# A change to a kernel

A Trainium2 kernel in Tile for eight cores. Each change is traced through the code before it is run; then its result is given, and at the end why.

## The reference

~~~python
import jax, jax.numpy as jnp
from jax import lax
import numpy as np
D_MODEL = 1024
BATCH = 1
SEQ = 1024
DEPTH = 1
N_MIXERS = 2
N_META = 16
FOX_HEADS = 16
FOX_HEAD_DIM = D_MODEL // FOX_HEADS
FOX_Q_BLOCK = 128
HGRN_EXPAND = 128
HGRN_HEADS = D_MODEL // HGRN_EXPAND
HGRN_DK = HGRN_EXPAND
HGRN_DV = D_MODEL // HGRN_HEADS
HGRN_CHUNK = 64
FFN_HIDDEN = -(-8 * D_MODEL // (3 * 256)) * 256
N_FOX = (DEPTH + N_MIXERS - 1) // N_MIXERS
N_HGRN = DEPTH // N_MIXERS
EPS = 1e-6
kernel_name = "fox_hgrn2_interleaved_meta_trunk"
def rms_norm(x, gain):
    xf = x.astype(jnp.float32)
    y = xf * lax.rsqrt(jnp.mean(xf * xf, axis=-1, keepdims=True) + EPS)
    return (y * gain.astype(jnp.float32)).astype(x.dtype)
def _fox_attend(q_blk, c_q, pos_q, k, v, c_k, pos_k):
    s = jnp.einsum('bhqd,bhkd->bhqk', q_blk, k).astype(jnp.float32) * (FOX_HEAD_DIM ** -0.5)
    s = s + (c_q[..., :, None] - c_k[..., None, :])
    s = jnp.where(pos_k[None, :] <= pos_q[:, None], s, -jnp.inf)
    p = jax.nn.softmax(s, axis=-1)
    return jnp.einsum('bhqk,bhkd->bhqd', p, v.astype(jnp.float32))
def fox_mixer(h, w_in, b_f, q_gain, k_gain, w_out):
    B, L, D = h.shape
    n_blk = (L - N_META) // FOX_Q_BLOCK
    proj = h @ w_in
    q, k, v, gate, f_logit = jnp.split(proj, [D, 2 * D, 3 * D, 4 * D], axis=-1)
    q = rms_norm(q.reshape(B, L, FOX_HEADS, FOX_HEAD_DIM), q_gain)
    k = rms_norm(k.reshape(B, L, FOX_HEADS, FOX_HEAD_DIM), k_gain)
    v = v.reshape(B, L, FOX_HEADS, FOX_HEAD_DIM)
    log_f = jax.nn.log_sigmoid(f_logit.astype(jnp.float32) + b_f.astype(jnp.float32))
    c = jnp.cumsum(log_f, axis=1).transpose(0, 2, 1)
    q, k, v = (t.transpose(0, 2, 1, 3) for t in (q, k, v))
    pos = jnp.arange(L)
    o_meta = _fox_attend(q[:, :, :N_META], c[:, :, :N_META], pos[:N_META],
                         k[:, :, :N_META], v[:, :, :N_META], c[:, :, :N_META], pos[:N_META])
    qb = q[:, :, N_META:].reshape(B, FOX_HEADS, n_blk, FOX_Q_BLOCK, FOX_HEAD_DIM).transpose(2, 0, 1, 3, 4)
    cb = c[:, :, N_META:].reshape(B, FOX_HEADS, n_blk, FOX_Q_BLOCK).transpose(2, 0, 1, 3)
    pb = pos[N_META:].reshape(n_blk, FOX_Q_BLOCK)
    o_real = lax.map(lambda a: _fox_attend(a[0], a[1], a[2], k, v, c, pos), (qb, cb, pb))
    o_real = o_real.transpose(1, 2, 0, 3, 4).reshape(B, FOX_HEADS, L - N_META, FOX_HEAD_DIM)
    o = jnp.concatenate([o_meta, o_real], axis=2).transpose(0, 2, 1, 3).reshape(B, L, D)
    o = o * jax.nn.sigmoid(gate.astype(jnp.float32))
    return (o.astype(h.dtype) @ w_out).astype(h.dtype)
def _hgrn_chunk(S, inp):
    q, k, v, g = inp
    C = q.shape[2]
    b = jnp.cumsum(g, axis=2)
    causal = jnp.tril(jnp.ones((C, C), dtype=bool))
    diff = b[:, :, :, None, :] - b[:, :, None, :, :]
    decay = jnp.exp(jnp.where(causal[..., None], diff, -jnp.inf))
    attn = jnp.einsum('bhtd,bhsd,bhtsd->bhts', q, k, decay)
    o = jnp.einsum('bhts,bhsv->bhtv', attn, v) + jnp.einsum('bhtd,bhdv->bhtv', q * jnp.exp(b), S)
    b_last = b[:, :, -1:, :]
    S_new = jnp.exp(b_last[:, :, 0, :])[..., None] * S + jnp.einsum(
        'bhsd,bhsv->bhdv', k * jnp.exp(b_last - b), v)
    return S_new, o
def hgrn2_mixer(h, w_in, lb, g_gain, w_out):
    B, L, D = h.shape
    n_chunk = (L - N_META) // HGRN_CHUNK
    proj = h @ w_in
    q, f_logit, i, g_out = jnp.split(proj, 4, axis=-1)
    z = f_logit.astype(jnp.float32)
    lbf = lb.astype(jnp.float32)
    log_f = jnp.logaddexp(jnp.log(lbf), jnp.log1p(-lbf) + jax.nn.log_sigmoid(z))
    k = (1.0 - lbf) * jax.nn.sigmoid(-z)
    q = jax.nn.silu(q.astype(jnp.float32))
    v = i.astype(jnp.float32)
    heads = lambda t, d: t.reshape(B, L, HGRN_HEADS, d).transpose(0, 2, 1, 3)
    q, k, log_f, v = heads(q, HGRN_DK), heads(k, HGRN_DK), heads(log_f, HGRN_DK), heads(v, HGRN_DV)
    S0 = jnp.zeros((B, HGRN_HEADS, HGRN_DK, HGRN_DV), jnp.float32)
    S_meta, o_meta = _hgrn_chunk(S0, (q[:, :, :N_META], k[:, :, :N_META], v[:, :, :N_META], log_f[:, :, :N_META]))
    chunks = lambda t: t[:, :, N_META:].reshape(B, HGRN_HEADS, n_chunk, HGRN_CHUNK, t.shape[-1]).transpose(2, 0, 1, 3, 4)
    _, o_real = lax.scan(_hgrn_chunk, S_meta, (chunks(q), chunks(k), chunks(v), chunks(log_f)))
    o_real = o_real.transpose(1, 2, 0, 3, 4).reshape(B, HGRN_HEADS, L - N_META, HGRN_DV)
    o = jnp.concatenate([o_meta, o_real], axis=2).transpose(0, 2, 1, 3)
    o = rms_norm(o, g_gain) * jax.nn.silu(g_out.astype(jnp.float32).reshape(B, L, HGRN_HEADS, HGRN_DV))
    return (o.reshape(B, L, D).astype(h.dtype) @ w_out).astype(h.dtype)
def swiglu(h, w_in, w_out):
    gate, up = jnp.split(h @ w_in, 2, axis=-1)
    return ((jax.nn.silu(gate) * up) @ w_out).astype(h.dtype)
def setup_float32(seed: int = 0) -> dict:
    key = jax.random.key(0)
    ks = jax.random.split(key, 18)
    D = D_MODEL
    nrm = lambda k, shape, fan: jax.random.normal(k, shape, jnp.float32) * fan ** -0.5
    gain = lambda k, shape: 1.0 + 0.02 * jax.random.normal(k, shape, jnp.float32)
    return {
        "x": jax.random.normal(ks[0], (BATCH, SEQ, D), jnp.float32),
        "meta_tokens": jax.random.normal(ks[1], (N_META, D), jnp.float32),
        "attn_norm": gain(ks[2], (DEPTH, D)),
        "ffn_norm": gain(ks[3], (DEPTH, D)),
        "final_norm": gain(ks[4], (D,)),
        "fox_w_in": nrm(ks[5], (N_FOX, D, 4 * D + FOX_HEADS), D),
        "fox_b_f": jax.random.uniform(ks[6], (N_FOX, FOX_HEADS), jnp.float32, 1.0, 4.0),
        "fox_q_norm": gain(ks[7], (N_FOX, FOX_HEAD_DIM)),
        "fox_k_norm": gain(ks[8], (N_FOX, FOX_HEAD_DIM)),
        "fox_w_out": nrm(ks[9], (N_FOX, D, D), D),
        "hgrn_w_in": nrm(ks[10], (N_HGRN, D, 4 * D), D),
        "hgrn_lower_bounds": 0.1 * jax.random.normal(ks[11], (DEPTH, D), jnp.float32),
        "hgrn_g_norm": gain(ks[12], (N_HGRN, HGRN_DV)),
        "hgrn_w_out": nrm(ks[13], (N_HGRN, D, D), D),
        "ffn_w_in": nrm(ks[14], (DEPTH, D, 2 * FFN_HIDDEN), D),
        "ffn_w_out": nrm(ks[15], (DEPTH, FFN_HIDDEN, D), FFN_HIDDEN),
    }
def reference_float32(x, meta_tokens, attn_norm, ffn_norm, final_norm, fox_w_in, fox_b_f, fox_q_norm,
              fox_k_norm, fox_w_out, hgrn_w_in, hgrn_lower_bounds, hgrn_g_norm, hgrn_w_out,
              ffn_w_in, ffn_w_out):
    B = x.shape[0]
    meta = jnp.broadcast_to(meta_tokens[None].astype(x.dtype), (B, N_META, D_MODEL))
    h = jnp.concatenate([meta, x], axis=1)
    lb_soft = jax.nn.softmax(hgrn_lower_bounds.astype(jnp.float32), axis=0)
    lower_bounds = jnp.cumsum(lb_soft, axis=0) - lb_soft[0]
    for i in range(DEPTH):
        hn = rms_norm(h, attn_norm[i])
        j = i // N_MIXERS
        if i % N_MIXERS == 0:
            h = h + fox_mixer(hn, fox_w_in[j], fox_b_f[j], fox_q_norm[j], fox_k_norm[j], fox_w_out[j])
        else:
            h = h + hgrn2_mixer(hn, hgrn_w_in[j], lower_bounds[i], hgrn_g_norm[j], hgrn_w_out[j])
        h = h + swiglu(rms_norm(h, ffn_norm[i]), ffn_w_in[i], ffn_w_out[i])
    h = rms_norm(h, final_norm)
    return h[:, N_META:]
_drawn_inputs = setup_float32
def setup_float32(seed=0):
    import zlib
    import numpy as np
    out = dict(_drawn_inputs(seed))
    spreads = {}
    factors = {'meta_tokens': 3.561,
     'attn_norm': 8.0,
     'ffn_norm': 4.117,
     'final_norm': 2.873,
     'fox_q_norm': 8.0,
     'fox_k_norm': 8.0}
    for name, (base, spread) in spreads.items():
        noise = np.random.default_rng([zlib.crc32(name.encode()), seed]).standard_normal(out[name].shape)
        drawn = base * np.exp(spread * noise) if base else spread * noise
        out[name] = __import__('jax').numpy.asarray(drawn.astype(out[name].dtype))
    for name, factor in factors.items():
        out[name] = (out[name] * factor).astype(out[name].dtype)
    return out
def setup_inputs():
    return {k: jnp.asarray(v).astype(jnp.bfloat16) for k, v in setup_float32(0).items()}
def reference(**inputs):
    out = reference_float32(**{k: v.astype(jnp.float32) for k, v in inputs.items()})
    return jax.tree.map(lambda v: v.astype(jnp.bfloat16), out)
~~~

## The kernel

This version passes the check below. Parts that the changes do not touch are left out, as marked.

~~~python
import concourse.bass as bass
import concourse.tile as tile
from concourse import mybir
from concourse.kernels.custom_comms.operand import DstId, remote_transfer
from concourse.libnrt import PhysicalAddress, get_dma_mask_from_physical, logical_to_physical_core_id
BF, F16, F32 = mybir.dt.bfloat16, mybir.dt.float16, mybir.dt.float32
ACT = mybir.ActivationFunctionType
ALU = mybir.AluOpType
AX = mybir.AxisListType
D = 1024
KT = 8
NT = 8
HID = 2816
HB = 22
# ... lines 15 to 20 stand in the diff
    nc = tc.nc
    pid = nc.sync.partition_id()
    x = ins["x"][0]
    meta = ins["meta_tokens"]
    w_in = ins["fox_w_in"][0]
    out = outs[0][0]
    cpool = tc.sbuf_pool(name="const", bufs=1)
    work = tc.sbuf_pool(name="work", bufs=2)
    pp = tc.psum_pool(name="psum", bufs=1)
# ... lines 30 to 62 stand in the diff
        wfi, wfo, wo = {}, [], []
        def load_wfi(b):
            if b < 20:
                for a, o in enumerate((0, HID)):
                    t = cp.tile([128, KT, 512], BF, name="w8", tag="w8", bufs=16)
                    nc.sync.dma_start(out=t[:], in_=wfi_src[:, :, o + b * 128:o + b * 128 + 512])
                    for j in range(4):
                        wfi[a, b + j] = (t, j * 128)
                return
            t = cp.tile([128, KT, 512], BF, name="w8", tag="w8", bufs=16)
            for a, o in enumerate((0, HID)):
                nc.sync.dma_start(out=t[:, :, a * 256:(a + 1) * 256], in_=wfi_src[:, :, o + 20 * 128:o + 22 * 128])
                for j in range(2):
                    wfi[a, 20 + j] = (t, a * 256 + j * 128)
        def load_rows(src, lst, b, e):
# ... lines 78 to 87 stand in the diff
        xown = cp.tile([128, D], BF, name="xown")
        nc.sync.dma_start(out=xown[:], in_=x[bass.ds(pid * 128, 128), :])
        gffn = cp.tile([128, D], BF, name="gffn")
        nc.sync.dma_start(out=gffn[:], in_=ins["ffn_norm"][0:1, :].broadcast_to([128, D]))
        for b in range(4, HB, 4):
            load_wfi(b)
        gfin = cp.tile([128, D], BF, name="gfin")
# ... lines 95 to 105 stand in the diff
        nc.gpsimd.memset(neg_f[:], -1.0 / CS)
        upper = cp.tile([128, 128], F32, name="upper")
        nc.gpsimd.affine_select(out=upper[:], in_=neg_f[:], pattern=[[1, 128]], compare_op=ALU.is_ge,
                                fill=0.0, base=0, channel_multiplier=-1)
        zero_f = cp.tile([128, 128], F32, name="zero_f")
        nc.gpsimd.memset(zero_f[:], 0.0)
# ... lines 112 to 127 stand in the diff
        logf = cp.tile([128, 2, 9], F32, name="logf")
        pre = cp.tile([128, 2, 10], F32, name="pre")
        nc.vector.memset(pre[:, :, 0], 0.0)
        cneg = cp.tile([128, 2, 9], F32, name="cneg")
        vaug = cp.tile([128, 9, 130], BF, name="vaug")
        nc.vector.memset(vaug[:, :, 64:65], 1.0)
        qk = cp.tile([128, 9, 4, 72], F16, name="qk")
        nc.gpsimd.memset(qk[:, :, 0:2, 64:66], 0.0)
        nc.gpsimd.memset(qk[:, :, 0:2, 66:69], CS)
        nc.gpsimd.memset(qk[:, :, 2:4, 64:66], CS)
        kgain = cp.tile([128, 1], F32, name="kgain")
        nc.gpsimd.memset(kgain[:], 1.0)
        wg = cp.tile([128, KT, 514], F16, name="wg", tag="wg_hy")
        def gains(dst):
# ... lines 142 to 217 stand in the diff
            la = wk.tile([128, 2, 5], F32, name="la", tag="la", bufs=2)
            nc.scalar.activation(out=la[:, :, 0:n], in_=z, func=ACT.Abs)
            nc.scalar.activation(out=la[:, :, 0:n], in_=la[:, :, 0:n], func=ACT.Exp, scale=-1.0)
            nc.scalar.activation(out=la[:, :, 0:n], in_=la[:, :, 0:n], func=ACT.Ln, bias=1.0)
            nc.vector.scalar_tensor_tensor(out=logf[:, :, lo:i + 1], in0=z, scalar=0.0, in1=la[:, :, 0:n], op0=ALU.min, op1=ALU.subtract)
            for h in range(2):
                nc.vector.tensor_tensor_scan(out=pre[:, h, lo + 1:i + 2], data0=ones_f[:, 0:n], data1=logf[:, h, lo:i + 1],
                                             initial=pre[:, h, lo:lo + 1], op0=ALU.mult, op1=ALU.add)
        def a_cumsum(lo, i):
            pc = bank()
            pcv = pc[:, 0:18].rearrange("p (h a) -> p h a", h=2)[:, :, lo:i + 1]
            nc.tensor.matmul(pcv, lhsT=upper[:], rhs=logf[:, :, lo:i + 1], start=True, stop=False)
            nc.tensor.matmul(pcv, lhsT=neg_f[:], rhs=pre[:, :, lo:i + 1], start=False, stop=True)
            kc = [qk[:, lo:i + 1, 2:4, 66 + lv].rearrange("p a h -> p h a") for lv in range(3)]
            cn = cneg[:, :, lo:i + 1]
            nc.vector.tensor_copy(kc[0], pcv)
            nc.vector.tensor_tensor(out=kc[1], in0=pcv, in1=kc[0], op=ALU.subtract)
            nc.vector.tensor_tensor(out=cn, in0=pcv, in1=kc[0], op=ALU.subtract)
            nc.vector.tensor_tensor(out=kc[2], in0=cn, in1=kc[1], op=ALU.subtract)
        def a_kTm():
            nc.vector.scalar_tensor_tensor(out=kgain[0:64, :], in0=gqk[:, 0:1], scalar=0.125, in1=gqk[:, 1:2], op0=ALU.mult, op1=ALU.mult)
            pt = bank(F16)
            for h in range(2):
                nc.tensor.transpose(pt[0:NA, h * 16:(h + 1) * 16], qk[0:16, 0, 2 + h, 0:NA], ident[0:16, 0:16])
            nc.vector.tensor_scalar(out=kTm[0:NA].rearrange("p h t -> p (h t)"), in0=pt[0:NA, 0:32], scalar1=kgain[0:NA, :], scalar2=None, op0=ALU.mult)
        def a_qT(g, h):
# ... lines 244 to 261 stand in the diff
                nc.tensor.matmul(pm[:, j * 16:(j + 1) * 16], lhsT=qT[h][:, i * 128:(i + 1) * 128], rhs=kTm[:, h, :], start=True, stop=True)
            nc.vector.reduce_max(mx[:, 0:nt, 0], pm[:, 0:nt * 16].rearrange("p (j k) -> p j k", k=16), axis=AX.X)
            yield
            for j in range(nt):
                i = t0 + j
                n = (i + 1) * 128
                lq = qT[h][:, i * 128:(i + 1) * 128]
                for a in range(0, n, 512):
                    e = min(n, a + 512)
                    b = bank()
                    nc.tensor.matmul(b[:, 0:e - a], lhsT=lq, rhs=kT[h][:, a:e], start=True, stop=e != n)
                    if e == n:
# ... lines 274 to 289 stand in the diff
            po = bank(F32, "po", 2)
            pov = po[:].rearrange("p (i n) -> p i n", n=128)
            qc = qT[h][:, t0 * 128:t0 * 128 + W]
            n_left = [nt + t0 * nt + nt * (nt + 1) // 2]
            def pv(parts):
                for (j, w, q0, off) in parts:
                    kp = w.shape[0]
                    for i4 in range(q0 // 128, nt):
                        n_left[0] -= 1
                        nc.tensor.matmul(pov[:, i4, 0:65], lhsT=w[:, off + i4 * 128 - q0:off + i4 * 128 - q0 + 128],
# ... lines 300 to 306 stand in the diff
            per = 512 // W
            groups = [tuple(range(j, j + per)) for j in range(0, t0, per)]
            groups += [(t0,), (t0 + 1, t0 + 3), (t0 + 2,)] if nt == 4 else [(t0, t0 + 1)]
# ... lines 310 to 326 stand in the diff
                yield
            for t in todo:
                pv(t)
# ... lines 330 to 336 stand in the diff
                nc.vector.scalar_tensor_tensor(out=obuf[:, i, 64 * h:64 * h + 64], in0=pov[:, i4, d0:d0 + 64], scalar=rd[:, i4:i4 + 1],
                                               in1=sig[:, i, 64 * h:64 * h + 64], op0=ALU.mult, op1=ALU.mult)
            yield
        def o_transpose(c):
# ... lines 341 to 416 stand in the diff
            inc = cc.remote_dma_broadcast_einops(orow[:], oT[:].rearrange("p (s t) -> p s t", s=8), remote_sem=recv, rearrange="R p S t -> S p R t")
            cc.wait_inc(recv, inc, acquire=[orow[:]])
        hy = cp.tile([128, 2, 2, 512], F32, name="hy", tag="wg_hy")
        h1, y = hy[:, 0], hy[:, 1]
        hg = cp.tile([128, 2, 512], BF, name="hg", tag="qT0")
        hfT = cp.tile([128, KT, 128], F16, name="hfT", tag="qT1")
        ss2 = cp.tile([128, 4], F32, name="ss2")
        rr = cp.tile([128, 4], F32, name="rr")
        def square(src, k):
            jk = wk.tile([128, 512], BF, name="jk2", tag="jk2", bufs=1)
            nc.scalar.activation(out=jk[:, 0:src.shape[1]], in_=src, func=ACT.Square, accum_out=ss2[:, k:k + 1])
        def fold(k, init):
            nc.vector.tensor_scalar(out=rr[:, k:k + 1], in0=ss2[:, k:k + 1], scalar1=1.0 / D, scalar2=init, op0=ALU.mult, op1=ALU.add)
# ... lines 430 to 432 left out
        with tc.manual_schedule(engines={mybir.EngineType.PE, mybir.EngineType.DVE, mybir.EngineType.Activation}):
            busy(16)
            for a in range(2):
                b = bank()
                for kt in range(KT):
                    nc.tensor.matmul(b[:], lhsT=orow[:, kt, :], rhs=wo[kt][0][:, wo[kt][1], a * 512:(a + 1) * 512], start=(kt == 0), stop=(kt == KT - 1))
                nc.vector.tensor_tensor(out=h1[:, a, :], in0=b[:], in1=xown[:, a * 512:(a + 1) * 512], op=ALU.add)
                square(h1[:, a, :], a)
                if a == 0:
                    nc.scalar.preload_act_table(ACT.Sqrt)
                    fold(0, EPS)
                nc.vector.tensor_tensor(out=hg[:, a, :], in0=h1[:, a, :], in1=gffn[:, a * 512:(a + 1) * 512], op=ALU.mult)
            busy(20)
            fold(1, rr[:, 0:1])
            root(1)
            diag = wk.tile([128, 128], F16, name="diag", tag="diag", bufs=1)
            nc.vector.tensor_scalar(out=diag[:], in0=ident[:], scalar1=rr[:, 1:2], scalar2=None, op0=ALU.mult)
            for a in range(2):
                b = bank()
                for j in range(4):
                    nc.tensor.matmul(b[:, j * 128:(j + 1) * 128], lhsT=hg[:, a, j * 128:(j + 1) * 128], rhs=diag[:], start=True, stop=True)
                bv = b[:].rearrange("p (k t) -> p k t", t=128)
                if a:
                    nc.scalar.copy(hfT[:, 4:8, :], bv)
                else:
                    nc.vector.tensor_copy(hfT[:, 0:4, :], bv)
            busy(4)
            act = cp.tile([128, HB, 128], BF, name="act", tag="wraw_act")
            for b0 in range(0, HB, 4):
                n = min(4, HB - b0)
                b = (bank(), bank())
                for j in range(n):
                    for a, o in enumerate((0, HID)):
# ... lines 466 to 472 stand in the diff
            nc.scalar.preload_act_table(ACT.Sqrt)
            yv, hv = y.rearrange("p a n -> p (a n)"), h1.rearrange("p a n -> p (a n)")
            yo = cp.tile([128, 1024], BF, name="yo", tag="kT0")
            cols = ((0, 512), (512, 896), (896, 1024))
            for k, (n0, n1) in enumerate(cols):
                b = bank()
                for k_ in range(HB):
                    nc.tensor.matmul(b[:, 0:n1 - n0], lhsT=act[:, k_, :], rhs=wfo[k_][0][:, wfo[k_][1], n0:n1], start=(k_ == 0), stop=(k_ == HB - 1))
                nc.vector.tensor_tensor(out=yv[:, n0:n1], in0=b[:, 0:n1 - n0], in1=hv[:, n0:n1], op=ALU.add)
                square(yv[:, n0:n1], k)
                nc.vector.tensor_tensor(out=hv[:, n0:n1], in0=yv[:, n0:n1], in1=gfin[:, n0:n1], op=ALU.mult)
                fold(k, rr[:, k - 1:k] if k else EPS)
            root(2)
            for q in (2, 3):
                nc.vector.tensor_scalar(out=yo[:, q * 256:q * 256 + 256], in0=hv[:, q * 256:q * 256 + 256], scalar1=rr[:, 2:3], scalar2=None, op0=ALU.mult)
                q -= 2
                nc.scalar.activation(out=yo[:, q * 256:q * 256 + 256], in_=hv[:, q * 256:q * 256 + 256], func=ACT.Copy, scale=rr[:, 2:3])
        every = [cp.tile([128, 8, 512], BF, name="w8", tag="w8", bufs=16) for _ in range(2)]
        part = [every[q // 2][:, :, (q % 2) * 256:(q % 2) * 256 + 256] for q in range(4)]
        order = (2, 0, 3, 1)
        with tc.collective(replica_groups=[list(range(8))], shared_outs=[e[:] for e in every], sems=4) as cc:
            for arm in tc.SwitchCoreId([mybir.EngineType.Pool], n=256):
# ... lines 495 to 498 left out
                for q in order:
                    cc.remote_dma_fused([remote_transfer(
                        dst_ids=[DstId(rid=pa.rid, pnc=pa.pnc)], dma_engine_mask=mask[rank], remote_sem=cc.sems[q].sem,
                        src=yo[:, q * 256:q * 256 + 256], dst=part[q][:, rank, :])])
# ... lines 503 to 505 left out
        with tc.If(pid == 0):
            for q in order:
                nc.sync.dma_start(out=out.rearrange("(r p) f -> p r f", p=128)[:, :, q * 256:q * 256 + 256], in_=part[q])
~~~

## The check

Each version is built for the chip and then run in the instruction-level simulator with its race detector on. The run must end, and the outputs must be finite and agree with the reference within bounds. A version can fail by a data race, a semaphore race, a deadlock, NaN or inf, wrong values, a read of memory that it has not written, or a refusal by the build. The simulator fills memory that was never written with NaN and refuses most reads of bytes that still belong to an earlier tile. Tile gives a tile its slot at its first write; tiles of one tag take their slots in the order in which the code first writes them, while other ready work may be reordered; a deadlock over slots is found when the kernel is built. The race detector takes semaphore waits and drains, with what follows from them, as order. Queue order serves between TensorE's matmuls and transposes, except in the row-tile case below; on another engine it does not order a compute instruction's write after an earlier compute instruction's read, whatever the distance. It also counts as data races, when nothing orders them, two engines on one PSUM bank and 32-partition quadrant, reads included; two matmuls from different row tiles of one tiling mode into one bank and quadrant; and two Pool instructions in which different Q7 cores both read or both write the same 16 partitions, the cores being counted from each operand's start partition. A wait on an engine's compute instruction covers its earlier compute instructions. Most reads of SBUF or PSUM bytes last written under another tensor's name are refused, padding included.

## Change 1, to the kernel above

~~~diff
--- before.py
+++ after.py
@@ -15,6 +15,19 @@
 EPS = 1e-6
 NA = 69
 CS = 16.0
+ORDER = """
+S2 Z0 S0 Z1 G W1a R0 S1 R2 Z2 Z3 W1b W1c W1d Z4 S4 Z5 S3 Z6 R1 Q2 W2a W2b Z7 R3 W2c W2d N2 R4 Q1 Q4 Q3 V3 S5 V1 N1 Q0 N4
+S7 S6 V4 R5 N3 V2 N0 R7 R6 L0 Q7 q01 S8 V6 C0 R8 g0 Q5 N7 M Q6 Q8 K01 V5 N6 V7 N8 N5 V8 b_0 b_1 b_2 b_3 L1 q10 b_4 K00
+q00 q11 c_0 b_5 C1 a_0 a_1 a_2 b_6 a_3 K10 a_4 e_0 B_0 B_1 c_1 B_2 a_5 K11 c_2 c_3 B_3 c_4 a_6 c_5 c_6 B_4 B_5 A_0 g1
+c_7 c_8 d_0 c_9 A_1 e_1 e_2 A_2 B_6 e_3 c_10 A_3 e_4 C_0 d_1 C_1 A_4 C_2 C_3 d_2 A_5 C_4 e_5 C_5 d_3 C_6 d_4 e_6 A_6 C_7
+E_0 E_1 d_5 C_8 E_2 E_3 d_6 C_9 E_4 D_0 C_10 D_1 E_5 D_2 D_3 O0 E_6 E_7 D_4 D_5 D_6 O1
+"""
+ENGINES = """
+S0=ACT S1=DVE V1=ACT S2=DVE V2=DVE S3=ACT V3=ACT S4=DVE V4=DVE S5=DVE V5=DVE S6=ACT V6=ACT S7=ACT V7=DVE S8=ACT V8=ACT
+w1_0=ACT w1_1=ACT w1_2=DVE w1_3=ACT w1_4=POOL w1_5=DVE w1_6=ACT w1_7=DVE w2_0=ACT w2_1=ACT w2_2=ACT w2_3=POOL w2_4=DVE
+w2_5=DVE w2_6=DVE w2_7=DVE K00=ACT q00=ACT K01=ACT q01=DVE K10=ACT q10=ACT K11=ACT q11=ACT ma=ACT mb=ACT mc=ACT md=DVE
+me=ACT O0=DVE O1=DVE V0=DVE
+"""
 def input_shard_spec():
     return {}
 def kernel(tc, ins, outs):
@@ -30,33 +43,34 @@
     with cpool as cp, work as wk, pp as ps:
         def bank(dt=F32, tag="bk", bufs=6):
             return ps.tile([128, 512 if dt == F32 else 1024], dt, name=tag, tag=tag, bufs=bufs)
-        xg = [cp.tile([128, 4, D], BF, name="w8", tag="w8", bufs=16) for _ in range(2)]
-        xt = [xg[i // 4][:, i % 4, :] for i in range(NT)]
-        def load_x(eng, i, n):
-            eng.dma_start(out=xg[i // 4][:, i % 4:i % 4 + n, :],
-                          in_=x[i * 128:(i + n) * 128, :].rearrange("(j p) d -> p j d", p=128))
-        load_x(nc.scalar, 0, 2)
+        hT = [cp.tile([128, KT, 512], BF, name="w8", tag="w8", bufs=16) for _ in range(2)]
+        hTm = cp.tile([128, KT, 16], BF, name="hTm")
+        def load_xT(eng, t):
+            eng.dma_start_transpose(out=hT[t // 2][:, :, (t % 2) * 256:(t % 2) * 256 + 256], in_=x[t * 256:(t + 1) * 256, :])
+        load_xT(nc.scalar, 0)
+        nc.scalar.dma_start_transpose(out=hTm[:], in_=meta[:, :])
         g12 = cp.tile([8, 128], BF, name="g12")
         nc.scalar.dma_start(out=g12[:], in_=ins["attn_norm"][0].rearrange("(kt p) -> kt p", p=128))
-        xm = cp.tile([16, D], BF, name="xm")
-        nc.scalar.dma_start(out=xm[:], in_=meta[:, :])
-        gqk = cp.tile([64, 2], BF, name="gqk")
-        nc.gpsimd.dma_start(out=gqk[:, 0:1], in_=ins["fox_q_norm"][0].rearrange("(p o) -> p o", o=1))
-        nc.gpsimd.dma_start(out=gqk[:, 1:2], in_=ins["fox_k_norm"][0].rearrange("(p o) -> p o", o=1))
         nc.scalar.preload_act_table_set("natural_log_exp_and_others")
         wraw = cp.tile([128, KT, 514], BF, name="wraw", tag="wraw_act")
         w_src = w_in[:, 0:4 * D].rearrange("(kt p) (s c) -> p kt s c", p=128, s=4)
-        for s in range(4):
-            nc.sync.dma_start(out=wraw[:, :, s * 128:(s + 1) * 128],
-                              in_=w_src[:, :, s, bass.ds(pid * 128, 128)])
-        load_x(nc.sync, 2, 2)
+        def load_w(s, c0):
+            nc.sync.dma_start(out=wraw[:, :, c0:c0 + 128], in_=w_src[:, :, s, bass.ds(pid * 128, 128)])
+        load_w(0, 0)
+        load_w(1, 128)
+        load_xT(nc.sync, 1)
+        load_w(2, 256)
         nc.sync.dma_start(
-            out=wraw[:, :, 512:514],
+            out=wraw[:, :, 384:386],
             in_=w_in[:, bass.ds(pid * 2 + 4 * D, 2)].rearrange("(kt p) n -> p kt n", p=128))
+        load_w(3, 386)
         bfb = cp.tile([128, 2], BF, name="bfb")
         nc.sync.dma_start(out=bfb[:], in_=ins["fox_b_f"][0:1, bass.ds(pid * 2, 2)].broadcast_to([128, 2]))
-        load_x(nc.sync, 4, 2)
-        load_x(nc.sync, 6, 2)
+        load_xT(nc.sync, 2)
+        load_xT(nc.sync, 3)
+        gqk = cp.tile([64, 2], BF, name="gqk")
+        nc.sync.dma_start(out=gqk[:, 0:1], in_=ins["fox_q_norm"][0].rearrange("(p o) -> p o", o=1))
+        nc.sync.dma_start(out=gqk[:, 1:2], in_=ins["fox_k_norm"][0].rearrange("(p o) -> p o", o=1))
         wfi_src = ins["ffn_w_in"][0].rearrange("(kt p) n -> p kt n", p=128)
         wfo_src = ins["ffn_w_out"][0].rearrange("(b p) n -> p b n", p=128)
         wo_src = ins["fox_w_out"][0].rearrange("(kt p) n -> p kt n", p=128)
@@ -78,10 +92,6 @@
             t = cp.tile([128, 4, D], BF, name="w8", tag="w8", bufs=16)
             nc.sync.dma_start(out=t[:, 0:e - b, :], in_=src[:, b:e, :])
             lst.extend((t, j) for j in range(e - b))
-        hT = [cp.tile([128, 4, D], BF, name="w8", tag="w8", bufs=16) for _ in range(2)]
-        for t in hT:
-            nc.vector.memset(t[:, 0, 0:1], 0.0)
-        hTm = cp.tile([128, KT, 16], BF, name="hTm")
         load_wfi(0)
         load_rows(wo_src, wo, 0, 4)
         load_rows(wo_src, wo, 4, 8)
@@ -95,11 +105,15 @@
         nc.sync.dma_start(out=gfin[:], in_=ins["final_norm"].rearrange("(o n) -> o n", o=1).broadcast_to([128, D]))
         for b in range(0, HB, 4):
             load_rows(wfo_src, wfo, b, min(HB, b + 4))
+        zz = cp.tile([128, 256], BF, name="zz")
+        nc.vector.memset(zz[:], 0.0)
         ones_f = cp.tile([128, 128], F32, name="ones_f")
         nc.gpsimd.memset(ones_f[:], 1.0)
+        ones_b = cp.tile([128, 1], BF, name="ones_b")
+        nc.gpsimd.memset(ones_b[:], 1.0)
         ident = cp.tile([128, 128], F16, name="ident")
         identb = cp.tile([128, 128], BF, name="identb")
-        for t in (ident, identb):
+        for t in (identb, ident):
             nc.gpsimd.affine_select(out=t[:], in_=ones_f[:], pattern=[[-1, 128]], compare_op=ALU.is_equal,
                                     fill=0.0, base=0, channel_multiplier=1)
         neg_f = cp.tile([128, 128], F32, name="neg_f")
@@ -112,16 +126,8 @@
         mqk = cp.tile([128, 128], BF, name="mqk")
         nc.gpsimd.affine_select(out=mqk[:], in_=zero_f[:], pattern=[[-1, 128]], compare_op=ALU.is_ge,
                                 fill=-1e30, base=0, channel_multiplier=1)
-        mkq = cp.tile([128, 128], BF, name="mkq")
-        nc.gpsimd.affine_select(out=mkq[:], in_=zero_f[:], pattern=[[1, 128]], compare_op=ALU.is_ge,
-                                fill=-1e30, base=0, channel_multiplier=-1)
         expo = cp.tile([128, 4], F32, name="expo")
         nc.gpsimd.memset(expo[:], -0.5)
-        def rstd(out_ap, ss_ap, n, cols):
-            p = ss_ap.shape[0]
-            tmp = wk.tile([128, 4], F32, name="rs_tmp", tag="rs_tmp", bufs=4)
-            nc.gpsimd.tensor_scalar(out=tmp[0:p, 0:cols], in0=ss_ap, scalar1=1.0 / n, scalar2=EPS, op0=ALU.mult, op1=ALU.add)
-            nc.gpsimd.tensor_tensor(out=out_ap, in0=tmp[0:p, 0:cols], in1=expo[0:p, 0:cols], op=ALU.pow)
         g1 = cp.tile([128, KT], F32, name="g1")
         fbuf = cp.tile([128, 2, 9], F32, name="fbuf")
         nc.vector.memset(fbuf[:, :, 0], 1e4)
@@ -142,76 +148,98 @@
             pt = bank(BF)
             nc.tensor.transpose(pt[:, 0:8], g12[:], identb[0:8, 0:8])
             nc.vector.tensor_copy(dst[:], pt[:, 0:8])
-        def scale_w(c0, c1):
-            for kt in range(KT):
-                nc.vector.tensor_scalar(out=wg[:, kt, c0:c1], in0=wraw[:, kt, c0:c1], scalar1=g1[:, kt:kt + 1], scalar2=None, op0=ALU.mult)
+        on = dict(t.split("=") for t in ENGINES.split())
+        def scaled(which, out, in_, scale):
+            if on[which] == "ACT":
+                nc.scalar.activation(out=out, in_=in_, func=ACT.Copy, scale=scale)
+            else:
+                eng = nc.vector if on[which] == "DVE" else nc.gpsimd
+                eng.tensor_scalar(out=out, in0=in_, scalar1=scale, scalar2=None, op0=ALU.mult)
+        def copied(which, out, in_):
+            if on[which] == "ACT":
+                nc.scalar.copy(out, in_)
+            else:
+                nc.vector.tensor_copy(out, in_)
+        def scale_w(w, z):
+            c0, c1 = ((0, 256), (256, 514))[w - 1]
+            for kt in (2 * z, 2 * z + 1):
+                scaled(f"w{w}_{kt}", wg[:, kt, c0:c1], wraw[:, kt, c0:c1], g1[:, kt:kt + 1])
         qT = [cp.tile([128, 1024], F16, name=f"qT{h}", tag=f"qT{h}") for h in range(2)]
         kT = [cp.tile([128, 1024], F16, name=f"kT{h}", tag=f"kT{h}") for h in range(2)]
         kTm = cp.tile([128, 2, 16], F16, name="kTm")
         for t in (kTm, kT[0], qT[0], kT[1], qT[1]):
-            nc.gpsimd.memset(t[64:128], 0.0)
+            nc.vector.memset(t[64:128], 0.0)
         sig = cp.tile([128, 8, 128], F32, name="sig")
         obuf = cp.tile([128, 8, 128], BF, name="obuf")
         oT = cp.tile([128, 1024], BF, name="oT")
         st_ = {}
-        def busy(n):
+        def busy(n, src=None):
+            src = zz if src is None else src
             b = bank()
             for _ in range(n):
-                nc.tensor.matmul(b[:, 0:256], lhsT=identb[:], rhs=hT[0][:, 0, 0:256], start=True, stop=True)
-        def tile_of(i):
-            return (xm, 16) if i == 0 else (xt[i - 1], 128)
+                nc.tensor.matmul(b[:, 0:256], lhsT=zz[:, 0:128], rhs=src[:, 0:256], start=True, stop=True)
+        def rows(i):
+            return 16 if i == 0 else 128
         def xT(i, kt, n=1):
             if i == 0:
-                return hTm[:, kt:kt + n, :]
-            return hT[kt // 4][:, kt % 4:kt % 4 + n, (i - 1) * 128:i * 128]
+                return hTm[:, kt, :] if n == 1 else hTm[:, kt:kt + n, :]
+            t0 = (i - 1) % 4 * 128
+            h = hT[(i - 1) // 4]
+            return h[:, kt, t0:t0 + 128] if n == 1 else h[:, kt:kt + n, t0:t0 + 128]
+        def a_square(i):
+            sx = wk.tile([128, KT, 128], BF, name="sx", tag="sx", bufs=4)
+            o, a = sx[:, :, 0:rows(i)], xT(i, 0, KT)
+            if on[f"S{i}"] == "ACT":
+                nc.scalar.activation(out=o, in_=a, func=ACT.Square)
+            else:
+                eng = nc.vector if on[f"S{i}"] == "DVE" else nc.gpsimd
+                eng.tensor_tensor(out=o, in0=a, in1=a, op=ALU.mult)
+            st_["x", i] = sx
         def a_stat(i):
-            xx, p = tile_of(i)
-            junk = wk.tile([128, D], BF, name="junk", tag="junk", bufs=1)
-            ss = wk.tile([128, 1], F32, name="ss", tag="ss", bufs=4)
-            nc.scalar.activation(out=junk[0:p, :], in_=xx[0:p, :], func=ACT.Square, accum_out=ss[0:p, :])
-            r = wk.tile([128, 3], F32, name="r", tag="r", bufs=6)
-            rstd(r[0:p, 0:1], ss[0:p, :], D, 1)
-            nc.gpsimd.tensor_scalar(out=r[0:p, 1:2], in0=ss[0:p, :], scalar1=EPS / D, scalar2=EPS * EPS, op0=ALU.mult, op1=ALU.add)
-            nc.gpsimd.tensor_scalar(out=r[0:p, 2:3], in0=r[0:p, 0:1], scalar1=-1.0, scalar2=None, op0=ALU.mult)
+            p, sx = rows(i), st_["x", i]
+            b = bank()
+            for kt in range(KT):
+                nc.tensor.matmul(b[0:p, 0:1], lhsT=sx[:, kt, 0:p], rhs=ones_b[:], start=(kt == 0), stop=(kt == KT - 1))
+            r = wk.tile([128, 4], F32, name="r", tag="r", bufs=9)
+            nc.vector.tensor_scalar(out=r[0:p, 3:4], in0=b[0:p, 0:1], scalar1=1.0 / D, scalar2=EPS, op0=ALU.mult, op1=ALU.add)
+            nc.gpsimd.tensor_tensor(out=r[0:p, 0:1], in0=r[0:p, 3:4], in1=expo[0:p, 0:1], op=ALU.pow)
+            nc.gpsimd.tensor_scalar(out=r[0:p, 1:2], in0=r[0:p, 3:4], scalar1=EPS, scalar2=None, op0=ALU.mult)
+            if i:
+                nc.gpsimd.tensor_scalar(out=r[0:p, 2:3], in0=r[0:p, 0:1], scalar1=-1.0, scalar2=None, op0=ALU.mult)
             st_["r", i] = r
-        def a_transpose(i):
-            xx, p = tile_of(i)
-            bv = bank(BF, "po", 2)[:].rearrange("p (k t) -> p k t", t=128)
-            for kt in range(KT):
-                nc.tensor.transpose(bv[:, kt, 0:p], xx[0:p, kt * 128:(kt + 1) * 128], identb[0:p, 0:p])
-            nc.vector.tensor_copy(xT(i, 0, 4), bv[:, 0:4, 0:p])
-            nc.scalar.copy(xT(i, 4, 4), bv[:, 4:8, 0:p])
+        def values(i, v, f):
+            p, r = rows(i), st_["r", i]
+            scaled(f"V{i}" if i else "V0", vaug[0:p, i, :].rearrange("p (h d) -> p h d", d=65)[:, :, 0:64],
+                   v.rearrange("p (h d) -> p h d", d=64), r[0:p, 0:1])
+            nc.vector.scalar_tensor_tensor(out=fbuf[0:p, :, i], in0=f, scalar=r[0:p, 0:1], in1=bfb[0:p, :], op0=ALU.mult, op1=ALU.add)
         def a_projqk(i):
-            p = tile_of(i)[1]
-            r = st_["r", i]
+            p, r = rows(i), st_["r", i]
+            c0, nc_, nh = (0, 256, 4) if i else (128, 258, 2)
             pj = bank()
             for kt in range(KT):
-                nc.tensor.matmul(pj[0:p, 0:256], lhsT=xT(i, kt), rhs=wg[:, kt, 0:256], start=(kt == 0), stop=(kt == KT - 1))
-            pj4 = pj[0:p, 0:256].rearrange("p (a d) -> p a d", d=64)
+                nc.tensor.matmul(pj[0:p, 0:nc_], lhsT=xT(i, kt), rhs=wg[:, kt, c0:c0 + nc_], start=(kt == 0), stop=(kt == KT - 1))
+            pj4 = pj[0:p, 0:nh * 64].rearrange("p (a d) -> p a d", d=64)
             sq = wk.tile([128, 4, 64], F32, name="sq", tag="sq", bufs=2)
-            nc.scalar.activation(out=sq[0:p], in_=pj4, func=ACT.Square)
-            s4 = wk.tile([128, 4], F32, name="s4", tag="s4", bufs=3)
-            nc.vector.reduce_sum(s4[0:p, :], sq[0:p], axis=AX.X)
-            r4 = wk.tile([128, 4], F32, name="r4", tag="r4", bufs=3)
-            tmp = wk.tile([128, 4], F32, name="rs_tmp", tag="rs_tmp", bufs=4)
-            nc.gpsimd.tensor_scalar(out=tmp[0:p, :], in0=s4[0:p, :], scalar1=1.0 / 64, scalar2=r[0:p, 1:2], op0=ALU.mult, op1=ALU.add)
-            nc.gpsimd.tensor_tensor(out=r4[0:p, :], in0=tmp[0:p, :], in1=expo[0:p, :], op=ALU.pow)
+            nc.scalar.activation(out=sq[0:p, 0:nh], in_=pj4, func=ACT.Square)
+            if i == 0:
+                values(0, pj[0:p, 128:256], pj[0:p, 256:258])
+            s4 = wk.tile([128, 4], F32, name="s4", tag="s4", bufs=9)
+            nc.vector.reduce_sum(s4[0:p, 0:nh], sq[0:p, 0:nh], axis=AX.X)
+            r4 = wk.tile([128, 4], F32, name="r4", tag="r4", bufs=9)
+            tmp = wk.tile([128, 4], F32, name="rs_tmp", tag="rs_tmp", bufs=9)
+            nc.gpsimd.tensor_scalar(out=tmp[0:p, 0:nh], in0=s4[0:p, 0:nh], scalar1=1.0 / 64, scalar2=r[0:p, 1:2], op0=ALU.mult, op1=ALU.add)
+            nc.gpsimd.tensor_tensor(out=r4[0:p, 0:nh], in0=tmp[0:p, 0:nh], in1=expo[0:p, 0:nh], op=ALU.pow)
             st_["p", i] = (pj4, r4)
         def a_projv(i):
-            p = tile_of(i)[1]
-            r = st_["r", i]
             pj = bank()
             for kt in range(KT):
-                nc.tensor.matmul(pj[0:p, 0:258], lhsT=xT(i, kt), rhs=wg[:, kt, 256:514], start=(kt == 0), stop=(kt == KT - 1))
-            nc.vector.tensor_scalar(out=vaug[0:p, i, :].rearrange("p (h d) -> p h d", d=65)[:, :, 0:64],
-                                    in0=pj[0:p, 0:128].rearrange("p (h d) -> p h d", d=64), scalar1=r[0:p, 0:1], scalar2=None, op0=ALU.mult)
-            nc.vector.scalar_tensor_tensor(out=fbuf[0:p, :, i], in0=pj[0:p, 256:258], scalar=r[0:p, 0:1], in1=bfb[0:p, :], op0=ALU.mult, op1=ALU.add)
-            if i:
-                nc.scalar.activation(out=sig[:, i - 1, :], in_=pj[0:p, 128:256], func=ACT.Exp, scale=r[0:p, 2:3])
+                nc.tensor.matmul(pj[:, 0:258], lhsT=xT(i, kt), rhs=wg[:, kt, 256:514], start=(kt == 0), stop=(kt == KT - 1))
+            values(i, pj[:, 0:128], pj[:, 128:130])
+            nc.scalar.activation(out=sig[:, i - 1, :], in_=pj[:, 130:258], func=ACT.Exp, scale=st_["r", i][:, 2:3])
         def a_norm(i):
-            p = tile_of(i)[1]
+            p, nh = rows(i), 4 if i else 2
             pj4, r4 = st_["p", i]
-            nc.vector.tensor_tensor(out=qk[0:p, i, :, 0:64], in0=pj4, in1=r4[0:p, :].unsqueeze(2).broadcast_to([p, 4, 64]), op=ALU.mult)
+            nc.vector.tensor_tensor(out=qk[0:p, i, 4 - nh:4, 0:64], in0=pj4, in1=r4[0:p, 0:nh].unsqueeze(2).broadcast_to([p, nh, 64]), op=ALU.mult)
         def a_logf(lo, i):
             n = i + 1 - lo
             z = fbuf[:, :, lo:i + 1]
@@ -244,18 +272,18 @@
             pt = bank(F16)
             for j in range(4):
                 nc.tensor.transpose(pt[0:NA, j * 128:(j + 1) * 128], qk[:, 1 + 4 * g + j, h, 0:NA], ident[:])
-            nc.scalar.copy(qT[h][0:NA, g * 512:g * 512 + 512], pt[0:NA, 0:512])
+            copied(f"q{g}{h}", qT[h][0:NA, g * 512:g * 512 + 512], pt[0:NA, 0:512])
         def a_kT(g, h):
             pt = bank(F16)
             for j in range(4):
                 nc.tensor.transpose(pt[0:NA, j * 128:(j + 1) * 128], qk[:, 1 + 4 * g + j, 2 + h, 0:NA], ident[:])
-            nc.vector.tensor_scalar(out=kT[h][0:NA, g * 512:g * 512 + 512], in0=pt[0:NA, 0:512], scalar1=kgain[0:NA, :], scalar2=None, op0=ALU.mult)
+            scaled(f"K{g}{h}", kT[h][0:NA, g * 512:g * 512 + 512], pt[0:NA, 0:512], kgain[0:NA, :])
         def gate(g):
             s = sig[:, 4 * g:4 * g + 4, :]
             nc.scalar.activation(out=s, in_=s, func=ACT.Ln, bias=1.0)
             nc.scalar.activation(out=s, in_=s, func=ACT.Exp, scale=-1.0)
-        def p1(h, t0, nt):
-            mx = wk.tile([128, 4, 3], F32, name="mx", tag="mx", bufs=2)
+        def p1(u, h, t0, nt):
+            mx = wk.tile([128, 4, 3], F32, name="mx", tag="mx", bufs=5)
             pm = bank()
             for j in range(nt):
                 i = t0 + j
@@ -274,16 +302,16 @@
                         nc.tensor.matmul(b[:, e - a - 128:e - a], lhsT=identb[:], rhs=mqk[:], start=False, stop=True)
                     nc.vector.reduce_max(mx[:, j, 1 + a // 512:2 + a // 512], b[:, 0:e - a], axis=AX.X)
                     yield
-            m = wk.tile([128, 4], F32, name="m", tag="m", bufs=2)
+            m = wk.tile([128, 4], F32, name="m", tag="m", bufs=5)
             nc.vector.reduce_max(m[:, 0:nt], mx[:, 0:nt, 0:2 + t0 // 4], axis=AX.X)
-            nm = wk.tile([128, 4, 2], F16, name="nm", tag="nm", bufs=2)
+            nm = wk.tile([128, 4, 2], F16, name="nm", tag="nm", bufs=5)
             nc.vector.tensor_scalar(out=nm[:, 0:nt, 0], in0=m[:, 0:nt], scalar1=-1.0 / CS, scalar2=None, op0=ALU.mult)
             nc.vector.scalar_tensor_tensor(out=nm[:, 0:nt, 1], in0=m[:, 0:nt], scalar=-1.0 / CS, in1=nm[:, 0:nt, 0], op0=ALU.mult, op1=ALU.subtract)
             yield
             pt = bank(F16)
             for j in range(nt):
                 nc.tensor.transpose(pt[64:66, j * 128:(j + 1) * 128], nm[:, j, :], ident[:])
-            nc.vector.tensor_copy(qT[h][64:66, t0 * 128:(t0 + nt) * 128], pt[64:66, 0:nt * 128])
+            copied("m" + u, qT[h][64:66, t0 * 128:(t0 + nt) * 128], pt[64:66, 0:nt * 128])
             yield
         def p2(h, t0, nt):
             v0, W = 64 * h, nt * 128
@@ -300,7 +328,7 @@
                                          rhs=vaug[0:kp, j, v0:v0 + 65], start=(j == 0 and i4 == 0), stop=(n_left[0] == 0))
             b = bank()
             nc.tensor.matmul(b[0:16, 0:W], lhsT=kTm[:, h, :], rhs=qc, start=True, stop=True)
-            pTm = wk.tile([16, 512], BF, name="pTm", tag="pTm", bufs=2)
+            pTm = wk.tile([16, 512], BF, name="pTm", tag="pTm", bufs=5)
             nc.scalar.activation(out=pTm[:, 0:W], in_=b[0:16, 0:W], func=ACT.Exp)
             todo = [[(0, pTm, 0, 0)]]
             yield
@@ -310,17 +338,18 @@
             for grp in groups:
                 b = bank()
                 off, parts = 0, []
-                pT = wk.tile([128, 512], BF, name="pT", tag="pT", bufs=6)
+                pT = wk.tile([128, 512], BF, name="pT", tag="pT", bufs=9)
                 for j in grp:
                     q0 = max(0, 128 * (j - t0))
                     n = W - q0
-                    diag_ = j >= t0
-                    nc.tensor.matmul(b[:, off:off + n], lhsT=kT[h][:, j * 128:(j + 1) * 128], rhs=qc[:, q0:W], start=True, stop=not diag_)
-                    if diag_:
-                        nc.tensor.matmul(b[:, off:off + 128], lhsT=identb[:], rhs=mkq[:], start=False, stop=True)
+                    nc.tensor.matmul(b[:, off:off + n], lhsT=kT[h][:, j * 128:(j + 1) * 128], rhs=qc[:, q0:W], start=True, stop=True)
                     parts.append((j + 1, pT, q0, off))
                     off += n
                 nc.scalar.activation(out=pT[:, 0:off], in_=b[:, 0:off], func=ACT.Exp)
+                for (j, _, _, o) in parts:
+                    if j > t0:
+                        nc.gpsimd.affine_select(out=pT[:, o:o + 128], in_=pT[:, o:o + 128], pattern=[[1, 128]], compare_op=ALU.is_ge,
+                                                fill=0.0, base=0, channel_multiplier=-1)
                 todo.append(parts)
                 if len(todo) > 2:
                     pv(todo.pop(0))
@@ -330,7 +359,7 @@
                 yield
             assert n_left[0] == 0
             dcol, d0 = (64, 0) if h == 0 else (0, 1)
-            rd = wk.tile([128, 4], F32, name="rd", tag="rd", bufs=2)
+            rd = wk.tile([128, 4], F32, name="rd", tag="rd", bufs=5)
             nc.vector.reciprocal(rd[:, 0:nt], pov[:, 0:nt, dcol])
             for i4 in range(nt):
                 i = t0 + i4
@@ -341,76 +370,31 @@
             pt = bank(BF)
             for i4 in range(4):
                 nc.tensor.transpose(pt[:, i4 * 128:(i4 + 1) * 128], obuf[:, 4 * c + i4, :], identb[:])
-            nc.vector.tensor_copy(oT[:, c * 512:(c + 1) * 512], pt[:, 0:512])
-        def piece(g):
-            return lambda: next(g)
-        def emit(*steps):
-            for st in steps:
-                if isinstance(st, tuple):
-                    g, n = st
-                    if n:
-                        for _ in range(n):
-                            next(g)
-                    else:
-                        for _ in g:
-                            pass
+            copied(f"O{c}", oT[:, c * 512:(c + 1) * 512], pt[:, 0:512])
+        units = dict(a=(0, 0, 4), b=(1, 0, 4), c=(0, 4, 4), d=(1, 4, 2), e=(1, 6, 2))
+        gens = {u: p1(u, *v) for u, v in units.items()}
+        gens.update((u.upper(), p2(*v)) for u, v in units.items())
+        spans = ((0, 4), (5, 8))
+        steps = dict(G=lambda: gains(g1), M=a_kTm)
+        for i in range(9):
+            steps.update({f"S{i}": lambda i=i: a_square(i), f"R{i}": lambda i=i: a_stat(i), f"Q{i}": lambda i=i: a_projqk(i),
+                          f"N{i}": lambda i=i: a_norm(i), f"V{i}": lambda i=i: a_projv(i)})
+        for w in (1, 2):
+            for z in range(4):
+                steps[f"W{w}{'abcd'[z]}"] = lambda w=w, z=z: scale_w(w, z)
+        for g in range(2):
+            steps.update({f"L{g}": lambda g=g: a_logf(*spans[g]), f"C{g}": lambda g=g: a_cumsum(*spans[g]),
+                          f"g{g}": lambda g=g: gate(g), f"O{g}": lambda g=g: o_transpose(g)})
+            for h in range(2):
+                steps.update({f"K{g}{h}": lambda g=g, h=h: a_kT(g, h), f"q{g}{h}": lambda g=g, h=h: a_qT(g, h)})
+        with tc.manual_schedule(engines={mybir.EngineType.PE, mybir.EngineType.DVE, mybir.EngineType.Activation, mybir.EngineType.Pool}):
+            for name in ORDER.split():
+                if name[0] == "Z":
+                    busy(3)
+                elif name[1:2] == "_":
+                    next(gens[name[0]])
                 else:
-                    st()
-        def mix(g, f, ng=0):
-            k = 0
-            while ng == 0 or k < ng:
-                if next(f, StopIteration) is StopIteration:
-                    return
-                if next(g, StopIteration) is StopIteration:
-                    return
-                k += 1
-        with tc.manual_schedule(engines={mybir.EngineType.PE, mybir.EngineType.DVE, mybir.EngineType.Activation, mybir.EngineType.Pool}):
-            gains(g1)
-            a_transpose(1)
-            a_stat(1)
-            a_transpose(2)
-            a_stat(2)
-            a_transpose(0)
-            a_stat(0)
-            scale_w(0, 256)
-            a_projqk(0)
-            a_projqk(1)
-            scale_w(256, 514)
-            a_transpose(3)
-            a_stat(3)
-            for i in range(9):
-                if 1 <= i and i + 3 < 9:
-                    a_transpose(i + 3)
-                if i >= 2:
-                    a_projqk(i)
-                if i == 6:
-                    a_cumsum(0, 4)
-                a_projv(i)
-                if i >= 1:
-                    a_norm(i - 1)
-                if i == 4:
-                    a_logf(0, 4)
-                if 1 <= i and i + 3 < 9:
-                    a_stat(i + 3)
-                if i == 7:
-                    a_kTm()
-                    a_kT(0, 0)
-                    a_qT(0, 0)
-            a0, b0, c0, d0, d2 = p1(0, 0, 4), p1(1, 0, 4), p1(0, 4, 4), p1(1, 4, 2), p1(1, 6, 2)
-            A0, B0, C0, D0, D2 = p2(0, 0, 4), p2(1, 0, 4), p2(0, 4, 4), p2(1, 4, 2), p2(1, 6, 2)
-            emit((a0, 2), lambda: a_logf(5, 8), (a0, 1), lambda: a_kT(0, 1), lambda: a_qT(0, 1), lambda: a_norm(8), (a0, 3),
-                 lambda: a_cumsum(5, 8), (b0, 2), (a0, 0), (b0, 1), lambda: a_qT(1, 0), (b0, 1), lambda: gate(0),
-                 (A0, 2), (b0, 2), (A0, 1), lambda: a_kT(1, 0), (b0, 0), (A0, 1), lambda: a_kT(1, 1), lambda: a_qT(1, 1))
-            emit((c0, 2), (A0, 0))
-            mix(B0, c0, 6)
-            emit(lambda: gate(1), (c0, 1), (d0, 2), (c0, 0))
-            emit((B0, 0))
-            mix(C0, d0, 3)
-            emit((d2, 1), (d0, 0), lambda: o_transpose(0))
-            mix(C0, d2, 4)
-            emit((D0, 2), (d2, 0), (D0, 2), (C0, 0), (D0, 0))
-            emit((D2, 0))
-            o_transpose(1)
+                    steps[name]()
         orow = cp.tile([128, 8, 128], BF, name="orow")
         with tc.collective(replica_groups=[list(range(8))], shared_outs=[orow[:]], sems=1) as cc:
             (recv,) = cc.sems
@@ -466,7 +450,7 @@
                         wt, w0 = wfi[a, b0 + j]
                         for kt in range(KT):
                             nc.tensor.matmul(b[a][:, j * 128:(j + 1) * 128], lhsT=wt[:, kt, w0:w0 + 128], rhs=hfT[:, kt, :], start=(kt == 0), stop=(kt == KT - 1))
-                sg = wk.tile([128, 512], F32, name="sg", tag="sg", bufs=2)
+                sg = wk.tile([128, 512], F32, name="sg", tag="sx", bufs=4)
                 nc.scalar.activation(out=sg[:, 0:n * 128], in_=b[0][:, 0:n * 128], func=ACT.Silu)
                 nc.vector.tensor_tensor(out=act[:, b0:b0 + n, :], in0=b[1][:, 0:n * 128].rearrange("p (j t) -> p j t", t=128),
                                         in1=sg[:, 0:n * 128].rearrange("p (j t) -> p j t", t=128), op=ALU.mult)
~~~

### Trace

1. The diff, hunk by hunk.
- Adds `ORDER` and `ENGINES` strings.
- Drops `xg`, `xm`; `hT` becomes two `[128, KT, 512]` tiles of tag `w8`, filled by DMA transposes from the scalar and sync queues.
- `wraw` columns become q, k, v, f (384:386), gate (386:514); `gqk` loads move to sync.
- Adds `zz`, `ones_b`; drops `mkq`, `rstd`.
- `memset(t[64:128])` moves from gpsimd to vector.
- Square sums come from `sx` (4 bufs) and a matmul with `ones_b`; `r` has four columns.
- `a_projqk(0)` also yields v and f of the meta rows.
- p1/p2 buffer counts rise; `pT` is masked after Exp by `affine_select`.
- The emission is table-driven; `sg` joins tag `sx`.

2. Does SBUF fit? Bytes per partition, padded to 32.
- Const: w8 131072; hTm and g12 512; wraw 8224; bfb, gqk 64; xown, gffn, gfin 6144; zz 512; ones_f 512; ones_b 32; ident, identb 512; neg_f, upper, zero_f 1536; mqk 256; expo, g1 64; fbuf, logf, pre, cneg 384; vaug 2368; qk 5184; kgain 32; wg_hy 8224; qT, kT 8192; kTm 64; sig 4096; obuf, oT, orow 6144; ss2, rr 64. Sum 184192.
- Work: sx 8192; r 288; sq 2048; s4, r4, rs_tmp 864; la 128; mx 320; m, nm 320; pTm 5120; pT 9216; rd 160; jk2 1024; diag 256. Sum 27936.
- Total 212128, against 224 KiB less the 16 KiB descriptor scratch, about 208 KiB, by the Trainium skill's SBUF page. It fits with about 700 to spare.

3. Slots of `w8`. First writes in code order: hT 2, wfi(0) 2, wo 2, wfi 4..16 eight, wfi(20) one, wfo six: 21 tiles, then `every` two. Tiles 17 and 18 wait for hT, last read by projections. Tiles 19 and 20 reuse the two wo tiles, read in the output projection; 21 reuses a wfi(0) tile, read in the first FFN group. `gfin`, `xown` and `gffn` are queued before those blocked loads, and no load ahead of them needs wfo, so no cycle forms. The vector memset that once fixed hT's slots is gone, but the transposes precede `load_wfi(0)` in code.

4. Transposes. `out=hT[t // 2][:, :, (t % 2) * 256:...]` takes `x` rows 256t to 256t+255: 2-byte data, SBUF destination, HWDGE queues, 16 rows for meta. Two streams, scalar and sync, could corrupt each other, as the skill's DMA page says; Tile orders transposes of different streams. The 3-D output must mean feature kt·128+p at `[p, kt, t]`; the skill does not say how the builder maps it, and the shape [128, 8, 256] admits that reading.

5. Columns. `V`: 256:514 gives v 0:128, f 128:130, gate 130:258, as read. `Q0`: 128:386 gives k 0:128, v 128:256, f 256:258, as read. Q2 follows W1d; Q0 and V3 follow W2d. The qk write for i=0 is `4 - nh:4`, the k heads; meta q is never read.

6. Statistics. `r[:,3]` is ss/D+EPS, column 0 its −0.5 power, column 1 EPS times it; the old `ss·EPS/D + EPS²` is the same. bf16 rounding of 1024 squares averages out. The Pool operations touch only SBUF.

7. Step counts. Unit a or b: 1+4+2 = 7 yields; c: 1+8+2 = 11; d, e: 1+4+2 = 7. p2: A, B 1+3+2+1 = 7; C 1+7+2+1 = 11; D 7; E 1+4+2+1 = 8. `ORDER` holds exactly these numbers, and every key of `on` is defined.

8. Producers before consumers. L0 follows Q0, V1 to V4; C0 follows L0; M and K01 follow C0 and the norms. L1 follows V5 to V8; K10 and K11 follow C1. c_0 precedes K10 but reads only `qT[0]` (q10) and `kTm`; c_2 follows K10, and d_2 and e_2 follow K11. Each last p1 step precedes its p2: b_6/B_0, a_6/A_0, c_10/C_0, e_6/E_0, d_6/D_0. g0 precedes A_6 and B_6; g1 precedes C_10. O1 follows D_6.

9. PSUM. Can six `bk` banks run out? `pj` lives from Q to N. Peaks: Q1, Q4, Q3 live with V3 make 4; later Q5, Q6, Q8 and K01 make 4. Other banks are drained in their own step. `po`, two slots: first writes at B_2, A_2, C_2, E_2, D_2; B_6 precedes C_2, A_6 precedes E_2, C_10 precedes D_2. No deadlock.

10. sx: at most three live (1, 4, 3; then 5, 7, 6). nm, mx, m, pTm, rd: five units, five slots. pT: at most three per unit, two or three units overlapping, and each unit's pv comes in program order; nine suffice.

11. The mask. The parts carry j+1, so `j > t0` selects every diagonal block; `[[1,128]]` with −1 keeps query ≥ key. Exp now sees future keys. The gains of 8 give scores of spread about 64, and −c_k grows with the key, while m covers only allowed keys. So s−m can pass 88 and pT hold inf. Does it spread? `affine_select` with `fill=0.0` selects rather than multiplies, and pv pops only groups appended after that mask, so matmuls see zeros. What remains is whether an intermediate inf is itself refused; the stated requirement is on outputs.

12. Partitions and rights. `pT[:, o:o+128]` in place keeps each core on its own partitions. The statistics matmul contracts all 128 rows, so no row tile differs. The vector memsets of rows 64 to 127 precede the copies to 0:69. `busy` reads `zz`, written by its own memset.

13. Forecast: no certain fault. The riskiest new access is Exp on unmasked diagonal scores, closed by the selecting `affine_select` before pv; the transpose's layout comes next. The version should pass, with intermediate inf the main alternative.

Verdict before the run: it passes the check (chance of passing: 70 in 100).

### Result

The version produced NaN or inf.

~~~text
concourse.bass_interp.WorkerFailure: Worker process crashed during simulation: 1 (exit code 1), 2 (exit code 1), 3 (exit code 1), 4 (exit code 1), 5 (exit code 1), 6 (exit code 1), 7 (exit code 1), 8 (exit code 1)
Worker 1 raised bass_rust.NonfiniteError: dt.float32@bk_830_set:[[512, 128], [1, 512]]_acted has 1400 nonfinite elements, 2.13623046875%
(The other workers' errors are in this exception's `raised`, and on stderr.)
~~~

## Trying a fix

Step 11 found it: future keys reach Exp unmasked. Worker 1's message counts 1400 nonfinite of 65536 elements in the activated `bk_830_set`. The mask can enter PSUM before Exp; `mqk` as `lhsT` against `identb` supplies its transpose, without restoring the `mkq` tile.

~~~diff
--- before.py
+++ after.py
@@ -343,12 +343,10 @@
                     q0 = max(0, 128 * (j - t0))
                     n = W - q0
-                    nc.tensor.matmul(b[:, off:off + n], lhsT=kT[h][:, j * 128:(j + 1) * 128], rhs=qc[:, q0:W], start=True, stop=True)
+                    nc.tensor.matmul(b[:, off:off + n], lhsT=kT[h][:, j * 128:(j + 1) * 128], rhs=qc[:, q0:W], start=True, stop=j < t0)
+                    if j >= t0:
+                        nc.tensor.matmul(b[:, off:off + 128], lhsT=mqk[:], rhs=identb[:], start=False, stop=True)
                     parts.append((j + 1, pT, q0, off))
                     off += n
                 nc.scalar.activation(out=pT[:, 0:off], in_=b[:, 0:off], func=ACT.Exp)
-                for (j, _, _, o) in parts:
-                    if j > t0:
-                        nc.gpsimd.affine_select(out=pT[:, o:o + 128], in_=pT[:, o:o + 128], pattern=[[1, 128]], compare_op=ALU.is_ge,
-                                                fill=0.0, base=0, channel_multiplier=-1)
                 todo.append(parts)
                 if len(todo) > 2:
~~~

`mqk` holds -1e30 where the key exceeds the query; its transpose lands on the first 128 columns of each diagonal block, so Exp sees only allowed keys and very negative numbers, and the later Pool select is not needed. No tile or bank is added, so the SBUF and slot counts stand. The remaining risk is a fault hidden so far behind the stop, chiefly in the collective, the FFN or the final outputs. Chance of passing: 86 in 100.

The patched version passed the check.

The run confirms that the output check is met with no infinity out of Exp; it was not run on a chip. The patch cures the overflow. It gives up the change's masking on Pool after Exp and brings a TensorE mask matmul back for each diagonal block, while `mkq` stays dropped. Dropping the select and masking before Exp were tested only together.

## Why change 1 failed

The check fails a version that produces NaN or inf, and the run shows that an intermediate activation result counts. Before the change, the matmul with `mkq` added -1e30 before Exp, so future keys gave 0; `m` bounds only the allowed keys. The select writes `fill=0.0` before pv reads, so the printed code shows no inf reaching an output. On a chip no harm is shown: only the checker objects.

The trace in hindsight. Step 11 reached the place and stopped short. It found that `pT` could "hold inf", then held that "the stated requirement is on outputs". The check also lists "NaN or inf" among the failures without confining it to outputs. Step 13 called the unmasked Exp "closed by the selecting `affine_select`", which it is not, since the select runs after the Exp whose result is refused; the verdict put a pass at 70.

Step 10's count of `pT` holds: `todo` reaches three groups, the current trip's included, before the pop. The patched version keeps the same nine buffers.

To carry over. When a mask moves from before an Exp to after it, bound the unmasked argument against the fp32 limit near 88.7, using the maximum actually subtracted; a later select does not hide an inf from a checker that inspects each activation.
